# A change to a kernel

A Trainium2 kernel in raw Bass. Each change is traced through the code before it is run; then its result is given, and at the end why.

## The inputs

From the reference program:

~~~python
D_MODEL = 1024
BATCH = 1
SEQ = 256
DEPTH = 2
GRID_W = 64
CTX_LEN = 256
N_MIXERS = 4
BLOCK = 128
WINDOW = 128
WIN_HEADS = 16
WIN_KV = 4
WIN_HD = 64
AX_HEADS = 8
AX_KV = 2
AX_HD = 128
ML_HEADS = 4
ML_DK = 128
ML_DV = 256
ML_CHUNK = 128
D_FF = 2816
ROPE_THETA = 10000.0
EPS = 1e-6
NEG = -1e30
DEPTH_2 = 1
HEAD_DIM = 64
N_NSA_HEADS = 8
N_NSA_KV = 2
NSA_GROUP = N_NSA_HEADS // N_NSA_KV
N_FOX_HEADS = 8
D_NSA = N_NSA_HEADS * HEAD_DIM
D_FOX = N_FOX_HEADS * HEAD_DIM
D_MIX = D_NSA + D_FOX
D_KV = N_NSA_KV * HEAD_DIM
D_PROJ = D_NSA + 6 * D_KV + 3 * N_NSA_HEADS + 3 * D_FOX + N_FOX_HEADS
CMP_BLOCK = 32
CMP_STRIDE = 16
CMP_HIDDEN = 128
SEL_BLOCK = 64
SEL_TOPK = 16
WINDOW_2 = 512
Q_BLOCK = 128
N_EXPERTS = 32
TOP_K = 4
D_FF_2 = D_MODEL
SWIGLU_LIMIT = 7.0
SWIGLU_ALPHA = 1.702
PLE_DIM = 256
NEG_2 = -1e30
FORCED_SCORE = 1e9
_drawn_inputs = setup_inputs
def setup_inputs(seed=0):
    out = dict(first_inputs(seed))
    for name, value in second_inputs(seed + 1).items():
        if name != "x":
            out[name + "_2"] = value
    return out
def setup_inputs(seed=0):
    import zlib
    import numpy as np
    out = dict(_drawn_inputs(seed))
    spreads = {}
    factors = {'win_q_norm': 4.206,
     'win_k_norm': 3.993,
     'win_sink': 8.0,
     'pe_cmp_k_2': 3.532,
     'b_router_2': 3.022,
     'b_up_2': 8.0,
     'b_down_2': 8.0,
     'ln_ple_2': 150.082,
     'ln_f_2': 22.85}
    for name, (base, spread) in spreads.items():
        noise = np.random.default_rng([zlib.crc32(name.encode()), seed]).standard_normal(out[name].shape)
        drawn = base * np.exp(spread * noise) if base else spread * noise
        out[name] = jnp.asarray(drawn.astype(out[name].dtype))
    for name, factor in factors.items():
        out[name] = (out[name] * factor).astype(out[name].dtype)
    return out
~~~

## The kernel

This version passes the check below. Parts that the changes do not touch are left out, as marked.

~~~python
from contextlib import ExitStack
import numpy as np
import concourse.bass as bass
from concourse import mybir
F32 = mybir.dt.float32
F32R = mybir.dt.float32r
I32 = mybir.dt.int32
ALU = mybir.AluOpType
ACT = mybir.ActivationFunctionType
AX_X = mybir.AxisListType.X
P = 128
D = 1024
KC = D // P
T = 256
TT = 2 * T
# ... lines 16 to 25 left out
CMP_BLOCK, CMP_STRIDE, CMP_HIDDEN = 32, 16, 128
NCMP = (T - CMP_BLOCK) // CMP_STRIDE + 1
BLOCKS = 2 * NCMP + 1
# ... lines 29 to 35 stand in the diff
LATER = (T - CAP) // CAP
LIMIT, ALPHA = 7.0, 1.702
CELL = 2048
CELLS = 6
HALVES = 12
MCELLS = HALVES
MPAIRS = MCELLS // 2
# ... lines 43 to 79 left out
def plan_weights():
    plan, last, loads, at = {}, [None] * CELLS, [0] * CELLS, 0
    source = split = 0
# ... lines 83 to 88 left out
    for name, base, items in RUNS:
# ... lines 90 to 101 left out
PLAN, DENSE_ITEMS = plan_weights()
# ... lines 103 to 125 left out
def build(nc, wdense, wmoe, small_d, tab_d, tab2_d, x_d, ctx_d, p_d, wg_d, wr_d, bup_d, bdown_d, out_d):
    with ExitStack() as stack:
# ... lines 128 to 131 left out
        ring = sb("ring", [P, MCELLS * CELL])
        ring_at = nc.sbuf_base - MCELLS * CELL * 4
        hT = sb("hT", [P, KC, TT])
        aT_ = sb("aT", [P, KC * TT])
# ... lines 136 to 150 left out
        order = sb("order", [P, NE], I32)
        unread = sb("unread", [P, 4])
        ps = stack.enter_context(nc.psum_tensor("ps", [P, 8, 512], F32))
# ... lines 154 to 156 left out
        def table(name, a=0, b=None):
            o, w = TAB[name]
            return tab[:, o + a:o + (w if b is None else b)]
        ident = table("ident")
        aL = aT_[:, 0:KC * T].rearrange("p (c t) -> p c t", c=KC)
        landed = [sem(f"weights_landed{c}") for c in range(CELLS)]
# ... lines 163 to 170 left out
        def placed(name, at, size, parts=P):
            return nc.alloc_sbuf_tensor_at(name, [parts, size], F32R, offset=at)
        wd_hi = placed("wd_hi", ring_at + 4 * CELLS * CELL, 2 * CELL)[:].rearrange("p (b k n) -> p b k n", b=2, k=KC)
        wd_lo = placed("wd_lo", ring_at + 4 * (CELLS + 2) * CELL, 2 * CELL)[:].rearrange("p (b k n) -> p b k n", b=2, k=KC)
        ctx_hi = placed("ctx_hi", aT_at + 4 * KC * T, KC * T)[:].rearrange("p (c t) -> p c t", c=KC)
        ctx_lo = placed("ctx_lo", A_at + 4 * 2048, KC * T)[:].rearrange("p (c t) -> p c t", c=KC)
        ctx_f = A[:, 2048:2048 + KC * T].rearrange("p (c t) -> p c t", c=KC)
        aL_both = placed("aL_both", ring_at + 4 * (CELLS + 4) * CELL, 2 * KC * T)[:].rearrange("p (i c t) -> p i c t", i=2, c=KC)
        aL_hi, aL_lo = aL_both[:, 0], aL_both[:, 1]
# ... lines 180 to 187 stand in the diff
        def cell(c):
            return ring[:, c * CELL:(c + 1) * CELL].rearrange("p (k n) -> p k n", k=KC)
        def has_landed(e, name, k):
            x = PLAN[name]["first"][k]
            e.wait_ge(landed[x["cell"]], x["landed"])
            return cell(x["cell"])
# ... lines 194 to 272 left out
        def free(name, k):
            return (split_lo, split_count(name, k)) if name in SPLIT_STAGES else used(name, k)
# ... lines 275 to 304 left out
        oT2 = aT_[:, 2048:4096].rearrange("p (c t) -> p c t", c=KC)
# ... lines 306 to 308 left out
        tab2_in, gw_in, in_proj, in_copied = sem("tab2_in"), sem("gw_in"), sem("in_proj"), sem("in_copied")
# ... lines 310 to 317 left out
        x_gained, x_sq, x_acc = (sem(n) for n in ("x_gained", "x_sq", "x_acc"))
        x_acc_at = sq[:, 0, 0:T]
        ADDED_CHUNKS = {1: KC - 1, 2: 5, 3: KC - 1, 4: 5}
        def added(n):
# ... lines 322 to 331 stand in the diff
        m_act = A[:, 2048:2560].rearrange("p (c n) -> p c n", c=KC)
        m_gl = A[:, 2560:3584].rearrange("p (j c h n) -> p j c h n", j=2, c=4, h=2)
# ... lines 334 to 342 left out
        pos, wt, expert_of, b_up = passed[:, 0:2], passed[:, 2:4], passed[:, 4, 0:NE], passed[:, 5:21]
# ... lines 344 to 346 left out
        mine = A[:, 8528:8560]
# ... lines 348 to 353 left out
        u2 = A[:, 8640:9152]
# ... lines 355 to 358 left out
        xg2 = A[:, 9920:10176].rearrange("p (c n) -> p c n", c=KC)
# ... lines 360 to 377 left out
        x_turned, x_ready, route_proj, route_x = sem("x_turned"), sem("x_ready"), sem("route_proj"), sem("route_x")
        route_e, route_pos, route_w = sem("route_e"), sem("route_pos"), sem("route_w")
        spill_x, spill_ready, more_ready = sem("spill_x"), sem("spill_ready"), sem("more_ready")
# ... lines 381 to 384 left out
        moe = {k: sem("moe_" + k) for k in MOE_SEMS}
# ... lines 386 to 388 left out
        pair_landed = [sem(f"pair_landed{m}") for m in range(MPAIRS)]
        def since(M, name):
            a, b, c = MOE_SEMS[name]
            return (a + PASSES * b + c) * M
        main, more = 0, 1
        ple_proj, ple_sig, ple_x = sem("ple_proj"), sem("ple_sig"), sem("ple_x")
        pp_out, ple_t = sem("pp_out"), sem("ple_t")
        again_hi, again_lo, half_sum = sem("again_hi"), sem("again_lo"), sem("half_sum")
        TAIL_ORDER = (0, 1, 4, 5, 2, 3, 6, 7)
        pT = sq[:, 1, :].rearrange("p (k t) -> p k t", k=2)
# ... lines 399 to 404 stand in the diff
            at = 256 + kind * 1024 + n % 4 * T
            return W[:, at:at + T]
# ... lines 407 to 431 left out
        def _(sp):
            def load(name, k):
                p = PLAN[name]
                c, replaced = p["first"][k]["cell"], p["first"][k]["before"]
                if replaced is not None:
                    sp.wait_ge(*free(*replaced))
                sp.dma_start(ring[:, c * CELL:(c + 1) * CELL], wdense[p["source"] + k]).then_inc(landed[c], 16)
            def run(name, base, items):
                for k in range(base, base + items):
                    load(name, k)
            def stream(name):
# ... lines 443 to 462 stand in the diff
                if (name, base) == ("qkv", 2):
                    sp.dma_start(hT[:, :, T:TT], ctx_d).then_inc(ctx_in, 16)
            sp.dma_start(gw[:, 0], wg_d).then_inc(gw_in, 16)
            sp.dma_start(gw[:, 1], wr_d).then_inc(gw_in, 16)
            stream("w_in")
            sp.wait_ge(*ffn_at(1, "down", KC))
            sp.dma_start(tab2[:], tab2_d).then_inc(tab2_in, 16)
# ... lines 470 to 472 left out
            sp.wait_ge(b_o, 12)
            sp.wait_ge(b_out, 8)
            for j in range(2):
                sp.dma_start(b_raw[j * NE:(j + 1) * NE, :], bup_d[:, j * D:(j + 1) * D]).then_inc(bias_in, 16)
            sp.dma_start(b_down, bdown_d).then_inc(bias_in, 16)
            sp.dma_start(pT, p_d).then_inc(p_in, 16)
            sp.dma_start(hT[:, :, T:TT], wdense[PLAN["w_ple"]["source"]].rearrange("p (k n) -> p k n", k=KC)).then_inc(p_in, 16)
            def pair_fed(m):
                return 2 * (m + 1)
            def expert_weights():
                for m in range(MPAIRS):
                    if m in EARLY:
                        continue
                    if 2 * m < CELLS:
                        for k in (2 * m, 2 * m + 1):
# ... lines 488 to 516 stand in the diff
                sp.dma_start(out_d[:, a * T:b * T], aT_[:, a * T:b * T]).then_inc(out_done, 16)
            sp.wait_ge(out_done, 48)
        @block.gpsimd
        def _(pool):
# ... lines 521 to 528 left out
            def ffn(L):
                for j in range(FC):
                    pool.wait_ge(*ffn_at(L, "silu", j + 1))
                    pool.wait_ge(*ffn_at(L, "shift", j * 4 + 4))
                    pool.tensor_tensor(ff[:, j, T:TT], ffn_buf(2, j % 2), ffn_buf(1, j % 2), ALU.mult).then_inc(ffn_sem["act"], 1)
            def norm_squares(n):
                for c in range(1, ADDED_CHUNKS[n]):
                    pool.wait_ge(norm_sq, 8 * n + c + 1)
                    if c >= 2:
                        pool.wait_ge(x_acc, added(n) + c - 1)
                    pool.tensor_tensor(sq4[:, 3, :], sq4[:, 0 if c == 1 else 3, :], sq4[:, c % 3, :], ALU.add).then_inc(x_acc, 1)
            def square_sums():
                for c in range(1, KC):
                    pool.wait_ge(x_sq, c + 1)
                    if c >= 2:
                        pool.wait_ge(x_acc, X_ACC + c - 1)
                    pool.tensor_tensor(x_acc_at, oT2[:, 0, :] if c == 1 else x_acc_at, oT2[:, c, :], ALU.add).then_inc(x_acc, 1)
            def ple():
                def add_square(acc, first, seen, c):
                    pool.wait_ge(norm_sq, first + c + 1)
                    if c >= 2:
                        pool.wait_ge(x_acc, X_ACC + seen + c - 1)
                    pool.tensor_tensor(acc, sq4[:, 0, :] if c == 1 else acc, sq4[:, c % 4, :], ALU.add).then_inc(x_acc, 1)
# ... lines 552 to 555 left out
            def slope_times_distance():
                pool.wait_ge(tab2_in, 16)
# ... lines 558 to 571 left out
        def _(act):
# ... lines 573 to 880 left out
            def experts(M):
                def copy_xg(p):
                    act.wait_ge(moe["gather"], since(M, "gather") + p + 1)
                    act.activation(xg, ps[:, GATHER_BANK, :].rearrange("p (c n) -> p c n", c=KC), ACT.Copy).then_inc(moe["xg"], 1)
                def copy_u(p, j):
                    act.wait_ge(moe["fed"], since(M, "fed") + p * MCELLS + 4 * j + 4)
                    act.activation(u[:, j, :], ps[:, 4 + j, :], ACT.Copy).then_inc(moe["u"], 1)
                def copy_wide(p):
# ... lines 889 to 892 left out
                    act.activation(xg[:, 4:8], banks[1][:, :, 0:CAP], ACT.Copy).then_inc(moe["xg"], 1)
                    for i in range(2):
                        act.activation(xg2[:, 4 * i:4 * i + 4], banks[i][:, :, CAP:CAP + EXTRA], ACT.Copy).then_inc(extra_act, 1)
                def copy_u2(j):
                    act.activation(u2, ps[:, 7, :], ACT.Copy).then_inc(extra_act, 1)
# ... lines 898 to 900 left out
                def sigmoid(p, j):
                    act.wait_ge(moe["glu"], since(M, "glu") + p * 8 + 4 * j + 3)
                    act.activation(m_sig[:, j], m_gl[:, j, :, 0, :], ACT.Sigmoid, scale=ALPHA).then_inc(moe["sig"], 1)
                def one(p, e, first=False, tile=None, last=False, crowded=False, wide_next=False):
# ... lines 905 to 915 left out
                    act.wait_ge(moe["oht"], since(M, "oht") + p + 2)
                    act.activation(ohT, ps[:, 6, 0:T], ACT.Copy).then_inc(moe["ohT"], 1)
                    if crowded:
                        act.activation(ohT2, ps[:, 6, T:TT], ACT.Copy).then_inc(extra_act, 1)
# ... lines 920 to 928 left out
                    act.wait_ge(moe["fed"], since(M, "fed") + (p + 1) * MCELLS)
                    act.activation(y, ps[:, DOWN_BANK, :], ACT.Copy).then_inc(moe["y"], 1)
                    if crowded:
                        act.activation(y2, ps[:, 7, :], ACT.Copy).then_inc(extra_act, 1)
                    if last:
# ... lines 934 to 940 stand in the diff
                    one(0, 0, True)
                    for p in range(1, TURNED):
                        one(p, p, tile=p - 1)
                    with act.Fori(TURNED, CROWDED - 1) as p:
                        one(p, p)
                    one(CROWDED - 1, CROWDED - 1, wide_next=True)
                    one(CROWDED, CROWDED, crowded=True)
                    with act.Fori(CROWDED + 1, PASSES - 1) as p:
                        one(p, p)
                    need = load_need(act)
                    one(PASSES - 1, PASSES - 1, last=True)
                    return need
# ... lines 953 to 961 stand in the diff
                    act.wait_ge(landed[k], PLAN["gate"]["first"][k]["landed"] + 16)
                for k in range(2):
                    gate_round(k, again_hi)
            def ple():
                for n in range(KC):
# ... lines 967 to 970 left out
                    act.activation(aL_hi[:, c, :], hT[:, c, 0:T], ACT.Copy, scale=vec("ln_ple", c, c + 1)).then_inc(norm_hi, 1)
                    if n >= 4:
                        act.wait_ge(x_acc, X_ACC + KC - 1 + max(1, n - 4))
                    act.activation(sq4[:, n % 4, :], hT[:, c, 0:T], ACT.Square).then_inc(norm_sq, 1)
# ... lines 975 to 977 left out
                act.activation(rstd[:, 0:T], ps[:, 3, T:TT], ACT.Sqrt, bias=eps[:, 0:1]).then_inc(norm_root, 1)
                bring_in(ACT.Sigmoid, 1)
                for n in range(KC):
# ... lines 981 to 983 left out
                    act.activation(ple_buf(1, n), ple_buf(0, n), ACT.Sigmoid).then_inc(ple_sig, 1)
                    if n:
                        c = n - 1
                        act.wait_ge(h_updated, H_UPDATES["moe"] + c + 1)
                        act.wait_ge(x_acc, X_ACC + 2 * KC - 2 + (max(1, c - 4) if c >= 4 else 0))
                        act.activation(sq4[:, c % 4, :], hT[:, c, 0:T], ACT.Square).then_inc(norm_sq, 1)
# ... lines 990 to 997 left out
            def gained(c):
                act.activation(aL[:, c, :], hT[:, c, 0:T], ACT.Copy, scale=vec("ln_f", c, c + 1)).then_inc(x_gained, 1)
# ... lines 1000 to 1022 left out
        def _(dve):
# ... lines 1024 to 1047 left out
                dve.tensor_tensor(wd_lo[:, b], cell(PLAN[name]["first"][k]["cell"]), wd_hi[:, b].bitcast(F32),
                                  ALU.subtract).then_inc(split_lo, 1)
# ... lines 1050 to 1301 left out
            def attention2():
# ... lines 1303 to 1312 left out
                def step(ins):
                    n_x[0] += 1
                    ins.then_inc(c_x, 1)
                def own():
                    dve.wait_ge(c_x, n_x[0])
# ... lines 1318 to 1390 left out
                def sums(n):
# ... lines 1392 to 1397 left out
                    if kind < 3:
                        scale = st[:, 16:20]
                        gate = gates.rearrange("p s (c h k) -> p c k h s", c=4, h=2)[:, c, kind]
# ... lines 1401 to 1432 left out
            def route():
                n = [0]
                def step(ins):
                    n[0] += 1
                    ins.then_inc(route_x, 1)
                def own():
                    dve.wait_ge(route_x, n[0])
                step(dve.memset(lgx[:, :, NE:NE + 8], -3e38))
                step(dve.memset(pos[:, :, PASSES:PASSES + 1], -1.0))
                step(dve.tensor_copy(expert_of, table("slot", 0, NE)))
# ... lines 1443 to 1471 left out
            def route_weights(n):
                def step(ins):
                    n[0] += 1
                    ins.then_inc(route_x, 1)
                def own():
                    dve.wait_ge(route_x, n[0])
# ... lines 1478 to 1492 left out
            def spill():
                n = [0]
                def step(ins):
                    n[0] += 1
                    ins.then_inc(spill_x, 1)
                def own():
                    dve.wait_ge(spill_x, n[0])
                of_crowded = passed[:, :, CROWDED:CROWDED + 1]
                mine21 = mine.unsqueeze(1).broadcast_to([P, 21, NE])
                step(dve.scalar_tensor_tensor(out=key, in0=full[:, 0:NE], scalar=-1.0, in1=table("slot", 0, NE), op0=ALU.add, op1=ALU.subtract))
# ... lines 1503 to 1505 left out
                step(dve.tensor_scalar(key[:, CROWDED:CROWDED + 1], key[:, CROWDED:CROWDED + 1], 100.0, None, ALU.add))
                step(dve.memset(key[:, 0:1], -1000.0))
                step(dve.tensor_scalar(more_f, full_sum, 300.0, None, ALU.is_ge))
                own()
                step(dve.max(first8, key))
                dve.tensor_copy(need_more[:], more_f).then_inc(more_ready, 1)
# ... lines 1512 to 1517 stand in the diff
                step(dve.tensor_reduce(chosen_row, swap_tmp, AX_X, ALU.add))
                own()
                step(dve.tensor_tensor(swap_tmp, passed[:, :, 0:NE], of_crowded.broadcast_to([P, 21, NE]), ALU.subtract))
                own()
                step(dve.tensor_tensor(swap_tmp, swap_tmp, mine21, ALU.mult))
                own()
                step(dve.tensor_tensor(passed[:, :, 0:NE], passed[:, :, 0:NE], swap_tmp, ALU.subtract))
# ... lines 1525 to 1531 stand in the diff
                own()
                assert n[0] == SPILL_STEPS
            def experts(M, n_route=None):
                where = pos if M == main else left
                def rows(p):
                    for s in range(2):
                        ins = dve.tensor_scalar(oh[:, s, :], table("slot", 0, CAP), where[:, s, p], None, ALU.is_equal)
# ... lines 1539 to 1541 left out
                        dve.tensor_scalar(oh_wide[:, s, 0:CAP], table("slot", 0, CAP), pos[:, s, p:p + 1], None, ALU.is_equal)
                        ins = dve.tensor_scalar(oh_wide[:, s, CAP:CAP + EXTRA], table("slot", CAP, CAP + EXTRA), beyond[:, s:s + 1], None,
                                                ALU.is_equal)
# ... lines 1545 to 1563 left out
                def one(p, e, crowded=False, wide_next=False):
                    dve.wait_ge(moe["gather"], since(M, "gather") + p + 1)
# ... lines 1566 to 1571 left out
                    dve.wait_ge(moe["oht"], since(M, "oht") + p + 1)
# ... lines 1573 to 1576 left out
                    for j in range(2):
                        at = since(M, "glu") + p * 8 + 4 * j
                        g, l = m_gl[:, j, :, 0, :], m_gl[:, j, :, 1, :]
                        dve.wait_ge(moe["turn"], since(M, "turn") + p * 2 + j + 1)
# ... lines 1581 to 1589 left out
                        dve.wait_ge(moe["sig"], since(M, "sig") + p * 2 + j + 1)
# ... lines 1591 to 1608 left out
            def more_experts():
                dve.wait_ge(moe["comb"], PASSES)
                dve.memset(left[:, :, NE * LATER:NE * LATER + 1], -1.0).then_inc(spill_x, 1)
                for r in range(LATER):
                    dve.tensor_scalar(left[:, :, r * NE:(r + 1) * NE], pos[:, :, 0:NE], float(-CAP * (r + 1)), None, ALU.add).then_inc(spill_x, 1)
                dve.wait_ge(spill_x, SPILL_STEPS + 1 + LATER)
                experts(more)
                dve.wait_ge(moe["comb"], since(more, "comb") + NE * LATER + 1)
# ... lines 1617 to 1623 stand in the diff
                for n in range(KC + 1):
                    if n == 4:
                        dve.wait_ge(moe["comb"], PASSES)
                    if n < KC:
                        f = TAIL_ORDER[n]
                        dve.tensor_tensor(hT[:, f, 0:T], ps[:, f // 2, (f % 2) * T:(f % 2 + 1) * T], hT[:, f, 0:T], ALU.add).then_inc(h_updated, 1)
                    if n:
                        c = TAIL_ORDER[n - 1]
                        dve.wait_ge(norm_hi, x["split0"] + n)
                        dve.scalar_tensor_tensor(out=aL_lo[:, c, :], in0=hT[:, c, 0:T], scalar=vec("ln_ple", c, c + 1),
                                                 in1=aL_hi[:, c, :].bitcast(F32), op0=ALU.mult, op1=ALU.subtract).then_inc(norm_lo, 1)
                for k in range(1, 4):
                    dve.wait_ge(split_hi, split_count("gate", k))
# ... lines 1637 to 1640 left out
                def scaled(n):
                    dve.wait_ge(ple_proj, n + 1)
                    if n >= 4:
                        dve.wait_ge(ple_sig, n - 3)
# ... lines 1645 to 1651 stand in the diff
                for n in range(1, KC - 1):
                    scaled(n)
                    added(n - 1)
# ... lines 1655 to 1658 left out
                dve.wait_ge(x_acc, X_ACC + 2 * KC - 2 + 3)
                dve.tensor_tensor(sq4[:, 3, :], hT[:, KC - 1, 0:T], hT[:, KC - 1, 0:T], ALU.mult).then_inc(ple_x, 1)
# ... lines 1661 to 1663 left out
                for s in range(2):
                    dve.tensor_scalar(last_diag[:, s * P:(s + 1) * P], ident, last_rt[:, s:s + 1], None, ALU.mult).then_inc(ple_x, 1)
                dve.wait_ge(norm_sum, 8 * 8 + 1)
                for a, b in OUT_PARTS:
                    dve.wait_ge(x_gained, 2 * KC + b)
# ... lines 1669 to 1700 left out
            dve.wait_ge(split_hi, split_count("gate", 0))
# ... lines 1702 to 1705 left out
        def _(pe):
            def tile(out, w, src, Tn, signal=None):
                for k in range(KC):
                    mm = pe.matmul(out, w[:, k, :], src[:, k, 0:Tn], start=(k == 0), stop=(k == KC - 1))
                if signal is not None:
                    mm.then_inc(signal, 1)
# ... lines 1712 to 1900 left out
            def win_attention():
                def scores(c):
                    g = c // 2
                    for b in range(2):
                        half = slice(64 * b, 64 * b + 64)
# ... lines 1906 to 1987 left out
                            mm.then_inc(ffn_sem["fed"], 1)
# ... lines 1989 to 2010 left out
            def block2_in():
# ... lines 2012 to 2024 left out
                for k in range(KC):
                    t = k % 4
                    mm = pe.matmul(ps[NE * t:NE * (t + 1), 7, 0:T], gw[:, 0, k, :], aL[:, k, :], start=(k < 4), stop=(k >= 4),
                                   skip_group_check=True)
# ... lines 2029 to 2067 left out
            def attention2():
# ... lines 2069 to 2104 left out
                def outputs(n):
# ... lines 2106 to 2110 left out
                    if kind == 2:
# ... lines 2112 to 2114 left out
                        pe.matmul(ps[:, bank, 0:T], cmp_v[:, c // 2, (c % 2) * P:(c % 2 + 1) * P], cmp_PT, start=False, stop=False,
                                  skip_group_check=True)
# ... lines 2117 to 2125 left out
                def out_sum(i):
                    c = OUT_ORDER[i]
                    pe.wait_ge(norm_sq, 8 * 5 + i + 1)
                    pe.matmul(ps[:, 0, c // 4 * T:(c // 4 + 1) * T], table("mean"), aL[:, c, :], start=(i == 0), stop=(c % 4 == 3),
                              skip_group_check=True).then_inc(norm_sum, 1)
# ... lines 2131 to 2166 left out
            def logits(*chunks):
                for c in chunks:
                    pe.wait_ge(x_gained, c + 1)
# ... lines 2170 to 2174 left out
            def route():
                logits(6, 7)
                pe.wait_ge(x_acc, X_ACC + KC - 1)
# ... lines 2178 to 2180 left out
                for i in range(4):
# ... lines 2182 to 2184 left out
                    mm.then_inc(x_turned, 1)
# ... lines 2186 to 2190 left out
                pe.matmul(ps[:, 1, 64 + 2 * NE:64 + 3 * NE], table("ones"), chosen[:, 1, :], start=False, stop=True).then_inc(route_pos, 1)
# ... lines 2192 to 2203 left out
                mm.then_inc(turned_out, 1)
            def add_down_bias(n):
                pe.wait_ge(turned_ready, 3)
# ... lines 2207 to 2213 stand in the diff
                            mm = pe.matmul(ps[:, GATHER_BANK, c * CAP:(c + 1) * CAP], xt[:, s, c * P:(c + 1) * P], oh[:, s, :],
                                           start=(s == 0), stop=(s == 1))
                            if first and c == 0 and s == 0:
# ... lines 2217 to 2228 left out
                def gather_wide(chunks, p):
                    for c in chunks:
                        if c == 4:
                            pe.wait_ge(moe["ohT"], p + 2)
                        out = ps[:, (GATHER_BANK, 6)[c // 4], c % 4 * (CAP + EXTRA):(c % 4 + 1) * (CAP + EXTRA)]
                        for s in range(2):
                            mm = pe.matmul(out, xt[:, s, c * P:(c + 1) * P], oh_wide[:, s, :], start=(s == 0), stop=(s == 1))
                    if c == KC - 1:
                        mm.then_inc(moe["gather"], 1)
# ... lines 2238 to 2251 stand in the diff
                        pe.wait_ge(extra_act, EXTRA_ACT["ohT"][0])
                    for c in range(4):
                        mm = pe.matmul(ps[:, (4, 6)[j], 2 * EXTRA * c:2 * EXTRA * (c + 1)], u2[:, c * P:(c + 1) * P],
# ... lines 2255 to 2261 stand in the diff
                        for h in range(2):
                            mm = pe.matmul(ps[quarter(h, c), 7, :], m_act2[:, 4 * kh + c, :], w[:, c, h],
                                           start=(kh == 0 and c < 2), stop=(kh == 1 and c >= 2), skip_group_check=True)
                    mm.then_inc(moe["fed"], 2)
                def extra_combine():
                    pe.wait_ge(extra_act, EXTRA_ACT["y"][0])
                    for n in range(4):
                        for h in range(2):
                            rows, f = slice(h * CAP, (h + 1) * CAP), 4 * h + n
                            pe.matmul(ps[:, f // 2, (f % 2) * T:(f % 2 + 1) * T], y2[rows, n * P:(n + 1) * P], ohT2[rows, :],
                                      start=False, stop=True, skip_group_check=True)
                def turn(j, p):
                    pe.wait_ge(moe["u"], since(M, "u") + p * 2 + j + 1)
                    for c in range(4):
# ... lines 2276 to 2293 stand in the diff
                                           start=(kh == 0 and c == 0), stop=(kh == 1 and c == 3))
                    if not more_to_come:
                        mm.then_inc(moe["fed"], 2)
                def combine(p, first=False, last=False):
                    pe.wait_ge(moe["ohT"], since(M, "ohT") + p + 1)
                    pe.wait_ge(moe["y"], since(M, "y") + p + 1)
                    for n in range(4):
                        for h in range(2):
                            rows, f = slice(h * CAP, (h + 1) * CAP), 4 * h + n
                            mm = pe.matmul(ps[:, f // 2, (f % 2) * T:(f % 2 + 1) * T], y[rows, n * P:(n + 1) * P], ohT[rows, :],
                                           start=(first and n % 2 == 0), stop=True, skip_group_check=True)
                            if last and n == 1 and h == 1:
                                mm.then_inc(half_sum, 1)
                    mm.then_inc(moe["comb"], 1)
# ... lines 2308 to 2315 stand in the diff
                        combine(p, tile == 0)
                    if behind:
                        extra_combine()
                    turn(0, p)
# ... lines 2320 to 2327 stand in the diff
                        mm = pe.transpose(ps[:, 6, s * P:(s + 1) * P], ohw[:, s, :], ident)
                    if crowded:
# ... lines 2330 to 2348 left out
                    else:
                        if first:
                            pe.wait_ge(turned_ready, 3)
                        pe.wait_ge(moe["oh"], since(M, "oh") + p + 2)
# ... lines 2353 to 2355 left out
                    for kh in range(2):
                        pe.wait_ge(moe["act"], since(M, "act") + p * 2 + kh + 1)
# ... lines 2358 to 2360 left out
                    if tile is not None:
                        pe.wait_ge(p_in, 32)
                        pe.wait_ge(moe["ohT"], since(M, "ohT") + p + 2)
# ... lines 2364 to 2367 left out
                pe.wait_ge(moe["oh"], since(M, "oh") + 1)
                if M == main:
                    gather_by_token_half()
                else:
                    gather(range(KC), True)
                if M == main:
# ... lines 2374 to 2388 stand in the diff
                    need = load_need(pe)
                    with pe.If(need > 0):
# ... lines 2391 to 2402 left out
            def ple():
                x = NORMS[6]
                def low(n):
                    k, cols = n // 2, slice(n % 2 * P, n % 2 * P + P)
                    pe.wait_ge(split_lo, split_count("gate", k))
# ... lines 2408 to 2414 left out
                pe.wait_ge(split_hi, split_count("gate", 1))
# ... lines 2416 to 2420 left out
                pe.wait_ge(x_acc, X_ACC + 2 * KC - 2)
                pe.matmul(ps[:, 3, T:TT], table("mean"), norm6_acc, start=True, stop=True).then_inc(norm_sum, 8)
                for n in range(1, 4):
                    low(n)
                for n in range(4, KC):
                    if n % 2 == 0:
                        pe.wait_ge(split_hi, split_count("gate", n // 2))
# ... lines 2428 to 2433 left out
                pe.wait_ge(x_acc, X_ACC + 3 * KC - 5)
                for s in range(2):
                    pe.matmul(ps[:, 4, T + s:T + s + 1], norm7_acc[:, s * P:(s + 1) * P], table("mean", 0, 1), start=(s == 0), stop=False,
                              skip_group_check=True)
                pe.wait_ge(norm_sq, 8 * 7 + KC - 1)
                for s in range(2):
                    pe.matmul(ps[:, 4, T + s:T + s + 1], sq4[:, 2, s * P:(s + 1) * P], table("mean", 0, 1), start=False, stop=False,
                              skip_group_check=True)
                pe.wait_ge(ple_x, KC + 1)
                for s in range(2):
                    mm = pe.matmul(ps[:, 4, T + s:T + s + 1], sq4[:, 3, s * P:(s + 1) * P], table("mean", 0, 1), start=False, stop=True,
                                   skip_group_check=True)
                mm.then_inc(norm_sum, 8)
                pe.wait_ge(ple_x, KC + 3)
# ... lines 2448 to 2567 left out
    moe = np.concatenate([up, down], axis=1).reshape(NE * HALVES, P, CELL)
# ... lines 2569 to 2589 left out
~~~

## The check

Each version is built for the chip and then run in the instruction-level simulator with its race detector on. The run must end, and the outputs must be finite and agree with the reference within bounds. A version can fail by a data race, a semaphore race, a deadlock, NaN or inf, wrong values, a read of memory that it has not written, or a refusal by the build. The simulator fills memory that was never written with NaN and refuses most reads of bytes that still belong to an earlier tile.

## Change 1, to the kernel above

~~~diff
--- before.py
+++ after.py
@@ -29,7 +29,7 @@
 NE, TOP_K = 32, 4
 CAP = 64
 CROWDED = 16
-SPILL_STEPS = 16
+SPILL_STEPS = 20
 EXTRA = 32
 TURN_BANKS, GATHER_BANK, DOWN_BANK = (6, 4), 7, 5
 PASSES = NE
@@ -180,8 +180,8 @@
         ff_both = placed("ff_both", A_at, FC * TT)[:].rearrange("p (c i t) -> p i c t", c=FC, i=2)
         ff_hi, ff_lo = ff_both[:, 0], ff_both[:, 1]
         out_both = placed("out_both", A_at, 2 * KC * T)[:].rearrange("p (i c t) -> p i c t", i=2, c=KC)
-        g_lo = placed("g_lo", ring_at, 4 * CELL)[:].rearrange("p (b k n) -> p b k n", b=4, k=KC)
-        g_hi = placed("g_hi", ring_at + 4 * 4 * CELL, 4 * CELL)[:].rearrange("p (b k n) -> p b k n", b=4, k=KC)
+        g_lo = placed("g_lo", ring_at + 4 * CELLS * CELL, 4 * CELL)[:].rearrange("p (b k n) -> p b k n", b=4, k=KC)
+        g_hi = placed("g_hi", ring_at, 4 * CELL)[:].rearrange("p (b k n) -> p b k n", b=4, k=KC)
         sc_both = placed("sc_both", A_at + 4 * 2048, 2 * KC * T)[:].rearrange("p (i c t) -> p i c t", i=2, c=KC)
         sc_hi, sc_lo = sc_both[:, 0], sc_both[:, 1]
         split_hi, split_lo = sem("split_hi"), sem("split_lo")
@@ -322,10 +322,20 @@
             return sum(ADDED_CHUNKS[m] - 1 for m in range(1, n))
         X_ACC = added(5)
         OUT_ORDER = (0, 4, 1, 5, 2, 6, 3, 7)
-        def up_cells(k):
-            return ring[:, k * CELL:(k + 4) * CELL].rearrange("p (q k h n) -> p k h q n", q=2, k=KC, h=2)
-        def down_cells(k):
-            return ring[:, k * CELL:(k + 2) * CELL].rearrange("p (h k n) -> p k h n", h=2, k=4)
+        SLOTS = MPAIRS + 1
+        def pair_slot(M, p, m):
+            return (MPAIRS * p + m) % SLOTS if M == 0 else m
+        def slot_at(s):
+            return ring[:, 2 * s * CELL:2 * (s + 1) * CELL] if s < MPAIRS else aT_[:]
+        def slot_landed(M, p, m):
+            s = pair_slot(M, p, m)
+            sem, base = (pair_landed[s], 0) if s < MPAIRS else (tab2_in, 16)
+            return sem, base + 16 * ((MPAIRS * p + m) // SLOTS + 1 if M == 0 else (MPAIRS * NE - s + SLOTS - 1) // SLOTS + p + 1)
+        def up_pair(s):
+            return slot_at(s).rearrange("p (k h n) -> p k h n", k=KC, h=2)
+        def down_pair(s):
+            return slot_at(s).rearrange("p (h k n) -> p k h n", h=2, k=4)
+        GATE_CELL = 6
         y = A[:, 0:512]
         u = A[:, 512:1536].rearrange("p (j n) -> p j n", j=2)
         xg = A[:, 1536:2048].rearrange("p (c n) -> p c n", c=KC)
@@ -399,6 +409,8 @@
         TURNED, FLAG_READ = 9, 26
         def w_ple(k, n):
             return hT[:, 4 * k + n // 2, T + n % 2 * P:T + n % 2 * P + P]
+        def x_ple(n):
+            return hT[:, n // 2::4, T + n % 2 * P:T + n % 2 * P + P]
         def gate_bank(n):
             return (n + 4) % 8
         def ple_buf(kind, n):
@@ -443,20 +455,21 @@
                 run(name, 0, PLAN[name]["items"])
             up_rows = wmoe.rearrange("(g b) (i r) n -> g (b i) (r n)", b=2, r=2)
             down_rows = wmoe.rearrange("(g b) p n -> g p b n", b=2)
-            def load_pair(m, e):
-                into = ring[:, 2 * m * CELL:2 * (m + 1) * CELL]
+            def load_pair(m, e, slot):
+                into = slot_at(slot)
+                here = pair_landed[slot] if slot < MPAIRS else tab2_in
                 if m < UP_PAIRS:
-                    sp.dma_start(into, up_rows[m + e * MPAIRS]).then_inc(pair_landed[m], 16)
+                    sp.dma_start(into, up_rows[m + e * MPAIRS]).then_inc(here, 16)
                 else:
-                    sp.dma_start(into.rearrange("p (b n) -> p b n", b=2), down_rows[m + e * MPAIRS]).then_inc(pair_landed[m], 16)
+                    sp.dma_start(into.rearrange("p (b n) -> p b n", b=2), down_rows[m + e * MPAIRS]).then_inc(here, 16)
             EARLY = (1, 5, 2)
             def early_pairs():
                 sp.wait_ge(cmp_proj, 2)
-                load_pair(1, 0)
-                load_pair(5, 0)
+                load_pair(1, 0, 1)
+                load_pair(5, 0, 5)
                 for k in range(2):
                     sp.wait_ge(*free("w_out", k))
-                load_pair(2, 0)
+                load_pair(2, 0, 2)
             sp.dma_start(hT[:, :, 0:T], x_d).then_inc(h_in, 16)
             for name, base, items in RUNS[:RUNS.index(("w_in", 0, 11))]:
                 run(name, base, items)
@@ -488,29 +501,39 @@
                             sp.wait_ge(*free(*PLAN["moe"]["first"][k]["before"]))
                     elif 2 * m == CELLS:
                         sp.wait_ge(w_out_done, KC)
-                    load_pair(m, 0)
+                    load_pair(m, 0, m)
+                sp.wait_ge(x_turned, 4)
+                sp.wait_ge(x_acc, X_ACC + KC - 1)
                 sp.wait_ge(spill_ready, 1)
-                with sp.Fori(1, NE) as p:
-                    e = sp.value_load(order[0:1, bass.ds(p, 1)], min_val=0, max_val=NE - 1)
+                for p in range(1, NE):
+                    e = sp.value_load(order[0:1, p:p + 1], min_val=0, max_val=NE - 1)
                     for m in range(MPAIRS):
-                        sp.wait_ge(moe["fed"], p * MCELLS + pair_fed(m) - MCELLS)
-                        load_pair(m, e)
+                        s = MPAIRS * p + m
+                        if s >= SLOTS:
+                            sp.wait_ge(moe["fed"], 2 * (s - SLOTS + 1))
+                        load_pair(m, e, pair_slot(main, p, m))
             def more_weights():
                 def again(p, x):
                     e = sp.value_load(order[0:1, bass.ds(x, 1)], min_val=0, max_val=NE - 1)
                     for m in range(MPAIRS):
                         sp.wait_ge(moe["fed"], since(more, "fed") + p * MCELLS + pair_fed(m) - MCELLS)
-                        load_pair(m, e)
+                        load_pair(m, e, pair_slot(more, p, m))
                 sp.wait_ge(split_lo, split_count("gate", 0))
                 sp.wait_ge(split_hi, split_count("gate", 1))
                 for k in range(2, 4):
                     sp.wait_ge(landed[k], PLAN["gate"]["first"][k]["landed"])
+                sp.wait_ge(moe["fed"], since(more, "fed"))
                 passes(sp, more, again)
                 sp.wait_ge(moe["fed"], since(more, "fed") + NE * LATER * MCELLS)
                 for k in range(4):
-                    sp.dma_start(ring[:, k * CELL:(k + 1) * CELL], wdense[PLAN["gate"]["source"] + k]).then_inc(landed[k], 16)
+                    load_gate(k)
+            def load_gate(k):
+                c = GATE_CELL + k
+                sp.dma_start(ring[:, c * CELL:(c + 1) * CELL], wdense[PLAN["gate"]["source"] + k]).then_inc(landed[k], 16)
             expert_weights()
-            stream("gate")
+            for k in range(4):
+                sp.wait_ge(*free("moe", k))
+                load_gate(k)
             if_more(sp, more_weights)
             for n, (a, b) in enumerate(OUT_PARTS):
                 sp.wait_ge(norm_scaled, NORMS[7]["scaled0"] + n + 1)
@@ -934,7 +957,7 @@
                         gate_round(1, split_hi)
                     if tile is not None:
                         act.wait_ge(pp_out, tile + 1)
-                        act.activation(oT2[:, tile, :], ps[:, 6, T:TT], ACT.Copy).then_inc(x_gained, 1)
+                        act.activation(x_ple(tile), ps[:, 6, T:TT].rearrange("p (k n) -> p k n", k=2), ACT.Copy).then_inc(x_gained, 1)
                 copy_xg(0)
                 bring_in(ACT.Sigmoid, 2 + M)
                 if M == main:
@@ -953,9 +976,9 @@
                 else:
                     passes(act, M, one)
             def gate_round(k, signal):
-                w = has_landed(act, "gate", k)
-                act.wait_ge(moe["fed"], (PASSES - 1) * MCELLS + 8)
-                act.activation(g_hi[:, k], w, ACT.Copy).then_inc(signal, 1)
+                act.wait_ge(landed[k], PLAN["gate"]["first"][k]["landed"])
+                act.wait_ge(moe["fed"], (PASSES - 1) * MCELLS + (8 if k < 2 else 12))
+                act.activation(g_hi[:, k], cell(GATE_CELL + k), ACT.Copy).then_inc(signal, 1)
             def more_experts():
                 experts(more)
                 for k in range(4):
@@ -1512,6 +1535,15 @@
                 own()
                 step(dve.tensor_scalar(mine, key, first8[:, 0:1], None, ALU.is_equal))
                 own()
+                moved, order_f, moved_sum = u2[:, 0:NE], u2[:, NE:2 * NE], u2[:, 2 * NE:2 * NE + 1]
+                step(dve.scalar_tensor_tensor(out=moved, in0=table("slot", 0, NE), scalar=-float(CROWDED), in1=mine, op0=ALU.add, op1=ALU.mult))
+                own()
+                step(dve.tensor_tensor(order_f, table("slot", 0, NE), moved, ALU.subtract))
+                step(dve.tensor_reduce(moved_sum, moved, AX_X, ALU.add))
+                own()
+                step(dve.tensor_scalar(order_f[:, CROWDED:CROWDED + 1], moved_sum, float(CROWDED), None, ALU.add))
+                own()
+                dve.tensor_copy(order[:], order_f).then_inc(spill_ready, 1)
                 dve.wait_ge(turned_ready, 2)
                 step(dve.tensor_tensor(swap_tmp, passed[:, :, 0:NE], mine21, ALU.mult))
                 own()
@@ -1525,7 +1557,6 @@
                 own()
                 step(dve.tensor_copy(of_crowded.rearrange("p r n -> p (r n)"), chosen_row))
                 own()
-                dve.tensor_copy(order[:], expert_of).then_inc(spill_ready, 1)
                 step(dve.tensor_scalar(more_f, more_f, 1000.0, None, ALU.mult))
                 own()
                 step(dve.tensor_scalar(beyond, chosen_row[:, 0:2], more_f, None, ALU.subtract))
@@ -1617,7 +1648,7 @@
                 dve.wait_ge(again_hi, 1)
                 gate_split(0, again_lo)
             def gate_split(k, signal):
-                dve.tensor_tensor(g_lo[:, k], cell(k), g_hi[:, k].bitcast(F32), ALU.subtract).then_inc(signal, 1)
+                dve.tensor_tensor(g_lo[:, k], cell(GATE_CELL + k), g_hi[:, k].bitcast(F32), ALU.subtract).then_inc(signal, 1)
             def ple():
                 x = NORMS[6]
                 dve.wait_ge(half_sum, 1)
@@ -1645,7 +1676,8 @@
                     dve.tensor_tensor(ple_buf(0, n), ps[:, gate_bank(n), 0:T], rstd[:, 0:T], ALU.mult).then_inc(ple_t, 1)
                 def added(c):
                     dve.wait_ge(ple_sig, c + 1)
-                    dve.tensor_tensor(ple_buf(1, c), ple_buf(1, c), oT2[:, c, :], ALU.mult).then_inc(ple_x, 1)
+                    half = ple_buf(1, c).rearrange("p (k n) -> p k n", k=2)
+                    dve.tensor_tensor(half, half, x_ple(c), ALU.mult).then_inc(ple_x, 1)
                     dve.wait_ge(ple_x, c + 1)
                     dve.tensor_tensor(hT[:, c, 0:T], ple_buf(1, c), hT[:, c, 0:T], ALU.add).then_inc(h_updated, 1)
                 scaled(0)
@@ -2207,7 +2239,6 @@
                 pe.matmul(ps[:, n // 2, (n % 2) * T:(n % 2 + 1) * T], b_down[:, n * P:(n + 1) * P], wT,
                           start=False, stop=True, skip_group_check=True)
             def experts(M):
-                landings = 16 * PASSES * M
                 def gather(chunks, first=False):
                     for c in chunks:
                         for s in range(2):
@@ -2238,14 +2269,13 @@
                 def quarter(h, c):
                     t = 2 * h + c % 2
                     return slice(EXTRA * t, EXTRA * (t + 1))
-                def extra_up(j):
-                    w = up_cells(4 * j)
+                def extra_up(j, q, w):
                     pe.wait_ge(extra_act, EXTRA_ACT["xg"][0])
                     for c in range(KC):
                         for h in range(2):
-                            mm = pe.matmul(ps[quarter(h, c), 7, :], xg2[:, c, :], w[:, c, h], start=(c < 2), stop=(c >= KC - 2),
-                                           skip_group_check=True)
-                    mm.then_inc(moe["fed"], 4)
+                            mm = pe.matmul(ps[quarter(h, c), 7, q * T:(q + 1) * T], xg2[:, c, :], w[:, c, h], start=(c < 2),
+                                           stop=(c >= KC - 2), skip_group_check=True)
+                    mm.then_inc(moe["fed"], 2)
                 def extra_turn(j):
                     pe.wait_ge(extra_act, EXTRA_ACT["u"][j])
                     if j == 1:
@@ -2255,7 +2285,7 @@
                                        add_pairs.rearrange("p h n -> p (h n)"), start=True, stop=True)
                     mm.then_inc(extra_turned, 1)
                 def extra_down(kh, p):
-                    w = down_cells(8 + 2 * kh)
+                    w = down_pair(pair_slot(M, p, 4 + kh))
                     pe.wait_ge(extra_dve, EXTRA_DVE["act"][kh])
                     pe.wait_ge(moe["xg"], p + 2)
                     for c in range(4):
@@ -2276,18 +2306,20 @@
                         mm = pe.transpose(ps[:, TURN_BANKS[j], c * P:(c + 1) * P], u[:, j, c * P:(c + 1) * P], ident)
                     mm.then_inc(moe["turn"], 1)
                 def up(j, p, more_to_come=False):
-                    w = up_cells(4 * j)
                     for q in range(2):
-                        pe.wait_ge(pair_landed[2 * j + q], landings + 16 * p + 16)
+                        w = up_pair(pair_slot(M, p, 2 * j + q))
+                        pe.wait_ge(*slot_landed(M, p, 2 * j + q))
                         for c in range(KC):
                             for h in range(2):
-                                mm = pe.matmul(ps[h * CAP:(h + 1) * CAP, 4 + j, q * T:(q + 1) * T], xg[:, c, :], w[:, c, h, q],
+                                mm = pe.matmul(ps[h * CAP:(h + 1) * CAP, 4 + j, q * T:(q + 1) * T], xg[:, c, :], w[:, c, h],
                                                start=(c == 0), stop=(c == KC - 1))
-                        if not more_to_come:
+                        if more_to_come:
+                            extra_up(j, q, w)
+                        else:
                             mm.then_inc(moe["fed"], 2)
                 def down(kh, p, more_to_come=False):
-                    w = down_cells(8 + 2 * kh)
-                    pe.wait_ge(pair_landed[4 + kh], landings + 16 * p + 16)
+                    w = down_pair(pair_slot(M, p, 4 + kh))
+                    pe.wait_ge(*slot_landed(M, p, 4 + kh))
                     for c in range(4):
                         for h in range(2):
                             mm = pe.matmul(ps[h * CAP:(h + 1) * CAP, DOWN_BANK, :], m_act[:, 4 * kh + c, :], w[:, c, h],
@@ -2308,8 +2340,6 @@
                 def one(p, e, first=False, tile=None, last=False, crowded=False, wide_next=False, behind=False):
                     pe.wait_ge(moe["xg"], since(M, "xg") + p + 1)
                     up(0, p, crowded)
-                    if crowded:
-                        extra_up(0)
                     if first:
                         turn_weights()
                     else:
@@ -2320,8 +2350,6 @@
                     if crowded:
                         extra_turn(0)
                     up(1, p, crowded)
-                    if crowded:
-                        extra_up(1)
                     pe.wait_ge(moe["ohw"], since(M, "ohw") + p + 1)
                     pe.wait_ge(moe["glu"], since(M, "glu") + p * 8 + 1)
                     for s in range(2):
@@ -2374,15 +2402,15 @@
                     one(0, 0, True)
                     for p in range(1, TURNED):
                         one(p, p, tile=p - 1)
-                    with pe.Fori(TURNED, CROWDED - 1) as p:
+                    for p in range(TURNED, CROWDED - 1):
                         one(p, p)
                     one(CROWDED - 1, CROWDED - 1, wide_next=True)
                     one(CROWDED, CROWDED, crowded=True)
                     one(CROWDED + 1, CROWDED + 1, behind=True)
-                    with pe.Fori(CROWDED + 2, FLAG_READ) as p:
+                    for p in range(CROWDED + 2, FLAG_READ):
                         one(p, p)
                     def rest():
-                        with pe.Fori(FLAG_READ, PASSES - 1) as p:
+                        for p in range(FLAG_READ, PASSES - 1):
                             one(p, p)
                         one(PASSES - 1, PASSES - 1, last=True)
                         combine(PASSES, last=True)
~~~

### Trace

1. Hunks in order.
- `SPILL_STEPS` 16 to 20.
- `g_lo` moves to ring cells 6-9, `g_hi` to cells 0-3.
- `SLOTS = 7`: six ring pairs plus `aT_`, whose semaphore is `tab2_in`. `up_pair`/`down_pair` replace the cell views; `GATE_CELL = 6`.
- `x_ple(n)`: the `hT` upper half replaces `oT2` for the PLE product.
- `load_pair` takes a slot; SP unrolls its passes, with new waits on `x_turned`, `x_acc` and `fed`.
- Gate loads go to cells 6-9; `gate_round` and `gate_split` follow.
- ACT and DVE use `x_ple`.
- DVE computes `order` in `u2` scratch, earlier than before.
- PE: `extra_up` per half, slot waits, unrolled loops.

2. Is `aT_` a legal slot? It holds KC*TT = 8*512 = 4096 words and a ring pair is 2*2048 = 4096. `up_pair` splits 8*2*256 = 4096. The old view `(q k h n)` had one q per pair, so `w[:, c, h]` names the same bytes. `down_pair` is 2*4*512 = 4096, as before.

3. Load counts in main, with t = 6p + m. Pass 0 uses slots 0-5. p=1, m=0 is t=6, slot 6, and PE waits `tab2_in` >= 16 + 16*1 = 32: the table plus one pair. p=1, m=1 is t=7, slot 0, `pair_landed[0]` >= 32. A middle trip, p=16, m=0: t=96, slot 5, 16*(13+1) = 224, its fourteenth load. The last, t=191: slot 2, 16*28 = 448; t = 2, 9, ..., 191 is 28 loads. `EARLY` uses slots 1, 5, 2, which match pass 0.

4. Reuse of a slot. SP waits `fed` >= 2*(t-6). For t=7 that is 2, set once pair 0 has been read. For t=191 it is 370, the count after pair 184. PE reads pairs in the order m = 0..5 and adds 2 each. Each reload therefore follows PE's landing wait for the previous load, so two loads on one semaphore are never in flight together. The Trainium skill's DMA page warns of exactly that sharing; it does not occur here.

5. Can SP block? t=6 has no `fed` wait, pass 0 is loaded before the new waits, and pass 1 needs only `fed` produced by pass 0. `spill_ready` now precedes `turned_ready`, so it depends on less. No cycle appears in the printed lines.

6. First write of slot 6: who still uses `aT_`? `aL` feeds the logits and the route PE work ahead of `x_turned`; `oT2` holds squares that Pool sums. SP waits `x_turned` >= 4, the fourth route signal, and `x_acc` >= X_ACC + KC - 1, Pool's seventh sum. TensorE matmuls complete in program order, so the logits before the transposes are covered too. The transpose operands are left out. In the tail `gained` writes `aL` after the experts; slot 6 was last read at t=188.

7. Sharing `tab2_in`: can a pair meet the >= 16 wait in place of the table? SP starts t=6 only after `spill_ready`, downstream of second-block attention, whose Pool work waits for the table in `slope_times_distance`. The first 16 is already in by then. Other waiters are left out.

8. `x_ple(n)`: `hT[:, n // 2::4, ...]` names chunks n//2 and n//2+4, columns T + n%2*128. Those are exactly `w_ple(0, n)` and `w_ple(1, n)`. For n=7: chunks 3 and 7, last 128 columns. ACT writes after `pp_out` >= n+1, which follows the tile's matmuls; later tiles read other columns. Shapes are [P,2,128] on both sides, and DVE reads the same view. `hT[:, c, 0:T]` is disjoint. This is what frees `oT2` for slot 6.

9. Gate cells. The last pass uses t=186..191: slots 4, 5, 6, 0, 1, 2. Cells 6-7 (slot 3) were last used by t=185, done at `fed` 372. Cells 8-9 (slot 4) hold t=186, done at 374. `free("moe", k)` is left out, but it guarded cells 0-1 of pair 0 and 2-3 of pair 1 in the old last pass, so it cannot be met before 374 and 376. Both suffice.

10. `g_hi` cells 0-1 (slot 0, t=189) are free at 380 = 372+8; cells 2-3 (slot 1, t=190) at 382, and the code waits 384. `g_lo[:, k]` is cell 6+k, in place over the gate just as the old `g_lo` sat over `cell(k)`. `aL_both` in cells 10-11 is slot 5, t=187; `ple` waits `half_sum`, after every weight read.

11. The more path. Slot m is used directly; the offset (192 - s + 6)//7 gives 28 for s=0 and 27 for s=5 (5, 12, ..., 187), matching main. SP now waits for all main `fed` before overwriting, and for the gate cells' users as printed. Gates reload to 6-9 with one further 16, which `act.wait_ge(landed[k], ... + 16)` expects.

12. Crowded pass. `extra_up(j, q, w)` adds 2 per half, so `copy_u` still sees 4j+4 only after both extra halves; the unguarded `copy_u2` follows it. Does q=1's `start` damage q=0 in bank 7? The PSUM page of the Trainium skill says it clears bits, not data, in the written bank and quadrants. The q=0 group has ended, and each quadrant starts once per q, at c=0 or c=1. Columns 0-255 stay. `extra_up(1, ...)` still follows `extra_turn(0)`, which waits for the `u2` copy. Bank 7's gather output was copied before `extra_act` "xg".

13. `order`: with `mine` one-hot at e, `moved` is e-16 there, so order[e] = 16 and order[16] = sum+16 = e. The rest is identity, as the old swap gave. e=16 gives zeros, identity again. Each dependent step has `own()`. Four new `step` calls make 16+4 = 20, closing the assert. The copy increments `spill_ready`, not `spill_x`, as the removed copy did.

14. `u2` scratch: 65 of 512 columns, each written before it is read. The crowded ACT write of `u2` comes sixteen passes later, behind DVE signals. Whether an earlier tenant of those columns is still live is left out. The 31 `value_load` calls now written out on SP may need more registers; no printed line settles that.

15. No printed line gives a failure. The riskiest access is the first DMA into `aT_`, closed by `sp.wait_ge(x_turned, 4)` and the `x_acc` wait; the gate move closes on 372/374 and 380/384. What remains is the unseen tenancy of `u2`, the `tab2_in` sharing and registers. The forecast is a pass.

Verdict before the run: it passes the check (chance of passing: 75 in 100).

### Result

The version passed the check. It also gave the right result on a Trainium2 chip.

## Why change 1 passed

A near version failed with a semaphore race:

~~~text
SemaphoreRace: PE (I-13510) waits for semaphore $241 pair_landed0 >= 16, which can be met by SP (I-391) (incremented it to 16) and also by SP (I-413) (incremented it to 32): on hardware the wait may pass after either.
~~~

From that version to this one:

~~~diff
--- before.py
+++ after.py
@@ -328,4 +328,8 @@
         def slot_at(s):
             return ring[:, 2 * s * CELL:2 * (s + 1) * CELL] if s < MPAIRS else aT_[:]
+        def slot_landed(M, p, m):
+            s = pair_slot(M, p, m)
+            sem, base = (pair_landed[s], 0) if s < MPAIRS else (tab2_in, 16)
+            return sem, base + 16 * ((MPAIRS * p + m) // SLOTS + 1 if M == 0 else (MPAIRS * NE - s + SLOTS - 1) // SLOTS + p + 1)
         def up_pair(s):
             return slot_at(s).rearrange("p (k h n) -> p k h n", k=KC, h=2)
@@ -454,8 +458,9 @@
             def load_pair(m, e, slot):
                 into = slot_at(slot)
+                here = pair_landed[slot] if slot < MPAIRS else tab2_in
                 if m < UP_PAIRS:
-                    sp.dma_start(into, up_rows[m + e * MPAIRS]).then_inc(pair_landed[m], 16)
+                    sp.dma_start(into, up_rows[m + e * MPAIRS]).then_inc(here, 16)
                 else:
-                    sp.dma_start(into.rearrange("p (b n) -> p b n", b=2), down_rows[m + e * MPAIRS]).then_inc(pair_landed[m], 16)
+                    sp.dma_start(into.rearrange("p (b n) -> p b n", b=2), down_rows[m + e * MPAIRS]).then_inc(here, 16)
             EARLY = (1, 5, 2)
             def early_pairs():
@@ -2235,5 +2240,4 @@
                           start=False, stop=True, skip_group_check=True)
             def experts(M):
-                landings = 16 * PASSES * M
                 def gather(chunks, first=False):
                     for c in chunks:
@@ -2305,5 +2309,5 @@
                     for q in range(2):
                         w = up_pair(pair_slot(M, p, 2 * j + q))
-                        pe.wait_ge(pair_landed[2 * j + q], landings + 16 * p + 16)
+                        pe.wait_ge(*slot_landed(M, p, 2 * j + q))
                         for c in range(KC):
                             for h in range(2):
@@ -2316,5 +2320,5 @@
                 def down(kh, p, more_to_come=False):
                     w = down_pair(pair_slot(M, p, 4 + kh))
-                    pe.wait_ge(pair_landed[4 + kh], landings + 16 * p + 16)
+                    pe.wait_ge(*slot_landed(M, p, 4 + kh))
                     for c in range(4):
                         for h in range(2):
~~~

The pairs now rotate through seven slots, so a pair index m no longer names one buffer, and in this version the landing semaphore follows the slot. In the near version `load_pair` incremented `pair_landed[m]` and PE waited `pair_landed[2 * j + q]`. Pass 0's pair 0 (t=0, slot 0) raises it to 16. Pass 1's pair 0 (t=6, slot 6) raises it to 32 with no `fed` wait, since `if s >= SLOTS` is false at 6. Nothing orders it after PE's wait for 16, or after the increment that this wait counts. The message gives that semaphore and the values 16 and 32; that the two SP instructions are these loads is the reading from the code.

In the passing version `here = pair_landed[slot] if slot < MPAIRS else tab2_in` sends t=6 to `tab2_in`. The next increment of `pair_landed[0]` is t=7, behind `fed` >= 2. PE raises `fed` to 2 only after its wait for 16 and the matmuls on the pair.

The message supplies the rule: an increment that a wait did not count must not be able to meet it. The Trainium skill's DMA page gives the chip's reason: engines finish independently, so two DMAs in flight on one semaphore can satisfy a wait early. It asks for one semaphore per in-flight slot. The near version on the chip: not run.

The trace in hindsight. Step 4 decided it: two loads on one semaphore are never in flight together, because each slot has its own semaphore and SP waits `fed` >= 2*(t-6) before it reloads the slot. The recount holds: t=7 waits 2, t=191 waits 370. Step 3 pairs each wait with its slot's count: 224 at t=96, 448 at t=191.



Steps 6, 7, 9 and 14 say which lines they lack. Steps 10 and 11 also lean on some: ACT's first waits in `ple`, and the `since(more, "fed")` constants.

For this build and simulation, the pass settles the doubts about `u2` tenancy, the `tab2_in` waiters and registers. The chip run gave the right result.

To carry over. When a buffer ring gets more slots than the items in one pass, check that each DMA's semaphore and its wait count follow the slot, and that, for the semaphore, the slot's next load is ordered after the wait on its previous one or after that one's increment.
